# Two-layer trunk with attention, feed-forward, gated recurrence and routed experts

A Trainium2 kernel in raw Bass, and a series of changes to it. Each change is traced through the code, then its result is given.

SP streams weight tiles into a ring of `SLOTS` slots, and each engine runs its own instruction stream, ordered only by explicit semaphores. PE multiplies and transposes into eight PSUM banks, ACT and DVE evacuate them, and the two banks of `PAIR` alternate under `pair_full` and `pair_free`. The recurrence keeps, per head, one state for each of the first three chunks, built by DVE from PE's key-value products. In the expert loop, four trips of two experts, PE gathers tokens with `pick`, runs gate, up and down products over seven groups, and scatters the previous expert's `ye` through `put`, which DVE adds into `y_t`. A second pass of the expert loop runs only when `flag` says that an expert was given more than `CAP` tokens.

## The inputs

The reference program's inputs, by name, type and shape:

~~~text
x: float32 [1, 256, 1024]
c: float32 [1, 1024]
positions: int32 [1, 256]
ada_w: float32 [2, 1024, 6144]
ada_b: float32 [2, 6144]
ln_g: float32 [2, 2, 1024]
ln_b: float32 [2, 2, 1024]
attn_w_in: float32 [1, 1024, 3072]
attn_w_out: float32 [1, 1024, 1024]
rec_w_in: float32 [1, 1024, 4096]
rec_lb_logits: float32 [2, 1024]
rec_norm_w: float32 [1, 1024]
rec_w_out: float32 [1, 1024, 1024]
ffn_w_gate: float32 [1, 1024, 2816]
ffn_w_up: float32 [1, 1024, 2816]
ffn_w_down: float32 [1, 2816, 1024]
router_w: float32 [1, 1024, 8]
moe_w_gate: float32 [1, 8, 1024, 3584]
moe_w_up: float32 [1, 8, 1024, 3584]
moe_w_down: float32 [1, 8, 3584, 1024]
~~~

## The kernel

This version passes the check below. Parts that the changes do not touch are left out, as marked.

~~~python
from contextlib import ExitStack
import numpy as np
import concourse.bass as bass
from concourse import mybir
ALU = mybir.AluOpType
ACT = mybir.ActivationFunctionType
AX = mybir.AxisListType
F32 = mybir.dt.float32
I32 = mybir.dt.int32
U32 = mybir.dt.uint32
U8 = mybir.dt.uint8
BF16 = mybir.dt.bfloat16
P = 128
D = 1024
SEQ = 256
NT = SEQ // P
KD = D // P
W = 512
NH = 8
HD = 128
ROPE = HD // 4
HALF = ROPE // 2
ROPE_THETA = 500000.0
CHUNK = 64
D_FF = 2816
NE = 8
D_FFE = 3584
DEPTH = 2
ALPHA = (2.0 * DEPTH) ** 0.25
LN_EPS = 1e-5
RMS_EPS = 1e-6
CAP = 128
SLOTS = 7
SCALE = HD ** -0.5
MASKED = -3.0e38
FGROUPS = [(g * W, min(W, D_FF - g * W)) for g in range(-(-D_FF // W))]
EGROUPS = D_FFE // W
ADA_UNITS = 6 * D // W
UNITS_PER_EXPERT = 3 * EGROUPS
ADA_IN_FFN = [3, 2, 2, 2, 3, 2]
ADA_STEPS = [k for n in ADA_IN_FFN for k in (n - n // 2, n // 2)]
TWO_PI = 2.0 * np.pi
# ... lines 43 to 45 left out
ROUND = 1.5 * 2.0 ** 23
PI_F = float(np.float32(3.1415925))
def plan_stream():
    s = [("ada", j) for j in range(4)]
    s += [("qkv", 0), ("qkv", 1), ("ada", 4), ("qkv", 2), ("ada", 5), ("qkv", 3), ("ada", 6),
          ("qkv", 4), ("ada", 7), ("qkv", 5), ("ada", 8), ("ada", 9), ("wo", 0), ("wo", 1)]
    a = 10
    for g in range(len(FGROUPS)):
        s += [("gate", g), ("up", g), ("down", g)]
        s += [("ada", a + i) for i in range(ADA_IN_FFN[g])]
        a += ADA_IN_FFN[g]
    assert a == DEPTH * ADA_UNITS
    s += [("rec", n) for n in range(8)] + [("rwo", 0), ("rwo", 1)]
    return s
STREAM = plan_stream()
UNIT_AT = {u: i for i, u in enumerate(STREAM)}
MOE0 = len(STREAM)
PE_RANK, ADA_RANK = {}, {}
# ... lines 64 to 67 left out
def expert_units():
    s = [("gate", 0), ("up", 0)]
    for g in range(1, EGROUPS):
        s += [("gate", g), ("up", g), ("down", g - 1)]
    return s + [("down", EGROUPS - 1)]
EXPERT_UNITS = expert_units()
EXPERT_AT = {u: i for i, u in enumerate(EXPERT_UNITS)}
def trunk_kernel(nc, x, c, positions, ada_w, ada_b, ln_g, ln_b, attn_w_in, attn_w_out, rec_w_in,
                 rec_lb_logits, rec_norm_w, rec_w_out, ffn_w_gate, ffn_w_up, ffn_w_down, router_w,
                 moe_w_gate, moe_w_up, moe_w_down, out):
    with ExitStack() as ctx:
        def sb(name, shape, dt=F32):
            return ctx.enter_context(nc.sbuf_tensor(name, shape, dt))
        def sem(name):
            return ctx.enter_context(nc.semaphore(name))
# ... lines 83 to 110 left out
        sm = sb("sm", [P, 2, 8])
        last = sb("last", [P, 2, NH, 4])
        rms = sb("rms", [P, NT, 2, NH])
        wr = sb("wr", [P, KD, NE])
# ... lines 115 to 121 left out
        bank = [ctx.enter_context(nc.psum_tensor(f"bank{i}", [P, W], F32)) for i in range(8)]
        PAIR = bank[0:2]
        GATE_B, UP_B, TURN_B, SMALL_B = bank[0:4]
        Y_B = bank[4:8]
# ... lines 126 to 141 left out
        intra = flat_d[:, 0:2 * SEQ].rearrange("p (b s) -> p b s", b=2)
        states = flat_d[:, 2 * SEQ:2 * SEQ + 6 * HD].rearrange("p (b j n) -> p b j n", b=2, j=3)
        y_flat = y_t[:, :, :].rearrange("p t d -> p (t d)")
        diags = [y_flat[:, 0:D], flat_d[:, 0:D], y_flat[:, 0:D],
                 big_a[:, :, :].rearrange("p k s -> p (k s)")[:, D:2 * D]]
        kv_products = [TURN_B[:, 0:P], SMALL_B[:, 0:P], TURN_B[:, P:2 * P]]
        ue_f = big_a[:, :, :].rearrange("p k s -> p (k s)").rearrange("p (b k s) -> p b k s", b=2, k=KD)
        slot_filled = [sem(f"slot_filled{i}") for i in range(SLOTS)]
# ... lines 150 to 179 left out
        gate_full = sem("gate_full")
        silu_ready = sem("silu_ready")
        up_full = sem("up_full")
        h_ready = sem("h_ready")
        hturn_full = sem("hturn_full")
        hf_ready = sem("hf_ready")
        recturn_full = sem("recturn_full")
        recturn_read = sem("recturn_read")
# ... lines 188 to 212 left out
        moe_sems = [{k: sem(f"{k}_{p}") for k in (
            "picks_ready", "pick_full", "ue_ready", "gate_full", "silu_ready", "up_full", "h_ready",
            "hturn_full", "hf_ready", "down_done", "ye_ready", "put_ready", "put_full", "put_added")} for p in range(2)]
        def wide(s):
            return ring[:, s, :].rearrange("p (k n) -> p k n", n=W)
        def tall(s):
            return ring[:, s, :].rearrange("p (k n) -> p k n", n=D)
        def columns(w, lo, n):
            return w.rearrange("(k p) n -> p k n", p=P)[:, :, lo:lo + n]
        def prologue_source(kind, a):
            if kind == "ada":
                return wide, W, columns(ada_w[a // ADA_UNITS], a % ADA_UNITS * W, W)
            if kind in ("qkv", "wo", "rec", "rwo"):
                w = {"qkv": attn_w_in, "wo": attn_w_out, "rec": rec_w_in, "rwo": rec_w_out}[kind]
                return wide, W, columns(w[0], a * W, W)
            lo, n = FGROUPS[a]
            if kind == "down":
                return tall, n // P, ffn_w_down[0, lo:lo + n, :].rearrange("(k p) n -> p k n", p=P)
            return wide, n, columns((ffn_w_gate if kind == "gate" else ffn_w_up)[0], lo, n)
        block = ctx.enter_context(nc.Block())
        def arrived(eng, i):
            eng.wait_ge(slot_filled[i % SLOTS], 16 * (i // SLOTS + 1))
            return i % SLOTS
# ... lines 236 to 241 left out
        def pair_claim(pe, n):
            if n >= 2:
                pe.wait_ge(pair_free, n - 1)
            return PAIR[n % 2]
        def used(i):
            kind, a = STREAM[i]
            if kind == "ada":
                return ada_summed, a + 1
            if kind == "qkv":
                first = {4: PAIR_AT["v0"], 5: PAIR_AT["v1"]}.get(a, PAIR_AT["qk"] + NT * a)
                return pair_full, first + NT
            if kind == "rec":
                return pair_full, PAIR_AT["rec"] + NT * (a + 1)
            if kind in ("wo", "rwo"):
                return y_full, (4 if kind == "rwo" else 0) + NT * (a + 1)
            return {"gate": gate_full, "up": up_full, "down": down_done}[kind], NT * (a + 1)
        EXPERT_DONE = {"gate": "gate_full", "up": "up_full", "down": "down_done"}
        @block.sync
        def _(sp):
# ... lines 261 to 267 left out
            def load_expert_unit(e, i):
                kind, g = EXPERT_UNITS[i]
                s = (MOE0 + i) % SLOTS
                if kind == "down":
                    w = moe_w_down[0].rearrange("e (k p) n -> p e k n", p=P)
                    src = w[:, bass.ds(e, 1), 4 * g:4 * g + 4, :]
                    dst = tall(s)
                else:
                    w = (moe_w_gate if kind == "gate" else moe_w_up)[0].rearrange("e (k p) n -> p e k n", p=P)
                    src = w[:, bass.ds(e, 1), :, g * W:(g + 1) * W]
                    dst = wide(s)
                sp.dma_start(dst, src.rearrange("p e k n -> p (e k) n")).then_inc(slot_filled[s], 16)
            def wait_expert_unit_used(me, e, i):
                kind, g = EXPERT_UNITS[i]
                sp.wait_ge(me[EXPERT_DONE[kind]], e * EGROUPS + (g + 1))
            def expert_weights(p):
                me = moe_sems[p]
# ... lines 285 to 308 left out
            def step(ins):
                n[0] += 1
                ins.then_inc(pool_step, 1)
            def settled():
                pool.wait_ge(pool_step, n[0])
# ... lines 314 to 342 left out
        def _(act):
            pair = [0]
            def pair_take():
                act.wait_ge(pair_full, pair[0] + 1)
                pair[0] += 1
                return PAIR[(pair[0] - 1) % 2]
# ... lines 349 to 358 left out
            def modulate(layer, vec):
                act.wait_ge(ada_cols_read, ADA_UNITS * layer + 2 * (vec + 2))
                for t in range(NT):
                    for half in range(2):
                        b = pair_take()
                        for j in range(4):
                            k = 4 * half + j
                            ins = act.activation(u_f[:, k, t * P:(t + 1) * P], b[:, j * P:(j + 1) * P], ACT.Identity,
                                                 scale=modc[:, layer, (vec + 1) * KD + k:(vec + 1) * KD + k + 1],
                                                 bias=modc[:, layer, vec * KD + k:vec * KD + k + 1])
                        ins.then_inc(pair_free, 1)
            def empty(dst, func=ACT.Copy, **kw):
                b = pair_take()
                act.activation(dst, b[:, 0:dst.free_size()], func, **kw).then_inc(pair_free, 1)
            def take_gate_row():
                for half in range(2):
                    empty(gate_row[:, half * W:(half + 1) * W])
            def load_ln_rows(layer, sub):
                act.dma_start(g_row, ln_g[layer, sub, :].partition_broadcast(P)).then_inc(ln_rows, 16)
                act.dma_start(b_row, ln_b[layer, sub, :].partition_broadcast(P)).then_inc(ln_rows, 16)
            def deviations(stage):
                for t in range(NT):
                    act.wait_ge(var_ready, NT * stage + t + 1)
                    act.activation(stat[:, t, 14:15], stat[:, t, 13:14], ACT.Sqrt).then_inc(std_ready, 1)
# ... lines 383 to 400 left out
            for h in range(NH + 2):
# ... lines 402 to 411 left out
                if 1 <= h <= NH:
                    act.wait_ge(turn_full, h)
                    if h >= 3:
                        act.wait_ge(head_full, h - 2)
                    act.activation(probs_f[:, (h - 1) % 2, :], TURN_B[:, 0:3 * P], ACT.Copy).then_inc(turn_free, 1)
                if h >= 2:
                    act.wait_ge(head_full, h - 1)
# ... lines 419 to 423 left out
            FSTEPS = len(FGROUPS) * NT
            for s in range(FSTEPS + 1):
                if s < FSTEPS:
                    width = FGROUPS[s // NT][1]
                    act.wait_ge(gate_full, s + 1)
                    if s >= 1:
                        act.wait_ge(hturn_full, s)
                    act.activation(h_t[:, 0:width], GATE_B[:, 0:width], ACT.Silu).then_inc(silu_ready, 1)
                if s >= 1:
                    width = FGROUPS[(s - 1) // NT][1]
                    act.wait_ge(hturn_full, s)
                    act.activation(h_f[:, 0:width // P, :].rearrange("p k s -> p (k s)"), TURN_B[:, 0:width],
                                   ACT.Copy).then_inc(hf_ready, 1)
            take_gate_row()
            deviations(1)
            modulate(1, 0)
            for u in range(8):
                for t in range(NT):
                    i = NT * u + t
                    if u < 4:
# ... lines 444 to 446 left out
                        empty(dst, ACT.Silu if u < 2 else ACT.Sigmoid)
                    elif u < 6:
                        empty(v_t[:, t, (u - 4) * W:(u - 3) * W])
                    else:
# ... lines 451 to 453 left out
            act.wait_ge(gcum_ready, 1)
            act.activation(last[:, 1], last[:, 0], ACT.Exp).then_inc(expg_ready, 1)
            act.activation(buf_c[:], buf_d[:], ACT.Exp).then_inc(expg_ready, 1)
            act.wait_ge(expg_used, 1)
            act.activation(buf_c[:], buf_d[:], ACT.Exp, scale=-1.0).then_inc(expng_ready, 1)
            act.wait_ge(expng_ready, 1)
            for h in range(NH):
                for j in range(3):
                    cols = buf_d[:, h, j * CHUNK:(j + 1) * CHUNK]
                    act.activation(cols, cols, ACT.Exp, bias=last[:, 0, h, j:j + 1], scale=-1.0).then_inc(expst_ready, 1)
            for j in range(4):
                t, half = j // 2, j % 2
# ... lines 466 to 494 left out
            for t in range(NT):
                act.wait_ge(gap_ready, t + 1)
                act.activation(rt[:, t, 5, 2:3], rt[:, t, 5, 0:1], ACT.Exp).then_inc(gap_exp, 1)
            take_gate_row()
            def experts(p):
                me = moe_sems[p]
                def gathered(count, half, buffer):
                    act.wait_ge(me["pick_full"], count)
                    for j in range(4):
                        k = 4 * half + j
                        ins = act.activation(ue_f[:, buffer, k, :], SMALL_B[:, j * P:(j + 1) * P], ACT.Identity,
                                             scale=modc[:, 1, 4 * KD + k:4 * KD + k + 1],
                                             bias=modc[:, 1, 3 * KD + k:3 * KD + k + 1])
                    ins.then_inc(me["ue_ready"], 1)
                def turned(count):
                    act.wait_ge(me["hturn_full"], count)
                    act.activation(h_f[:].rearrange("p k s -> p (k s)"), TURN_B[:], ACT.Copy)\
                       .then_inc(me["hf_ready"], 1)
                for j in range(4):
                    empty(put_all[:, SEQ + j * W:SEQ + (j + 1) * W])
                for half in range(2):
                    gathered(half + 1, half, 0)
                with act.Fori(0, NE // 2) as pr:
                    for r in range(2):
                        for g in range(EGROUPS):
                            done = pr * (2 * EGROUPS) + (r * EGROUPS + g)
                            act.wait_ge(me["gate_full"], done + 1)
                            act.wait_ge(me["hturn_full"], done)
                            act.activation(h_t[:], GATE_B[:], ACT.Silu).then_inc(me["silu_ready"], 1)
                            if g >= 1:
                                turned(done)
                            if g in (2, 4):
                                half = g // 2 - 1
                                gathered(pr * 4 + (2 * r + 2 + half + 1), half, (r + 1) % 2)
                        turned(pr * (2 * EGROUPS) + (r + 1) * EGROUPS)
                        act.wait_ge(me["down_done"], pr * (2 * EGROUPS) + (r + 1) * EGROUPS)
                        for half in range(2):
                            act.activation(ye[:, half * W:(half + 1) * W], Y_B[half][:],
                                           ACT.Copy).then_inc(me["ye_ready"], 1)
            experts(0)
            act.wait_ge(flag_ready, 1)
            overflow = act.value_load(flag[0:1, 0:1], min_val=0, max_val=1)
            with act.If(overflow > 0):
                experts(1)
            deviations(3)
            for t in range(NT):
                act.wait_ge(x_ready, 3 * NT + t + 1)
                act.dma_start(out[0, t * P:(t + 1) * P, :], x_t[:, t, :]).then_inc(out_stored, 16)
            act.wait_ge(out_stored, 16 * NT)
        @block.tensor
        def _(pe):
            pair = [0]
            def claim():
                n, pair[0] = pair[0], pair[0] + 1
                return pair_claim(pe, n)
            def product(dst, lhs_f, t, slot, n=W):
                for k in range(KD):
                    ins = pe.matmul(dst[:, 0:n], lhs_f[:, k, t * P:(t + 1) * P], wide(slot)[:, k, 0:n],
                                    start=(k == 0), stop=(k == KD - 1))
                return ins
            def turn_four(dst, ins_of):
                for j in range(4):
                    ins = pe.transpose(dst[:, j * P:(j + 1) * P], ins_of(j), ident[:])
                return ins
            def add_partitions(a):
                if a:
                    pe.wait_ge(ada_cols_read, a)
                pe.wait_ge(ada_summed, a + 1)
                for j in range(4):
                    pe.matmul(SMALL_B[:, j:j + 1], acc[:, a % 2, j * P:(j + 1) * P], ones[:, 0:1], start=True, stop=False)
                    ins = pe.matmul(SMALL_B[:, j:j + 1], adab[:, j * P:(j + 1) * P],
                                    ident[0:DEPTH * ADA_UNITS, a:a + 1], start=False, stop=True)
                ins.then_inc(ada_cols_full, 1)
            def turn_x(stage, tiles=range(NT)):
                for t in tiles:
                    if stage:
                        pe.wait_ge(x_ready, NT * (stage - 1) + t + 1)
                    for half in range(2):
                        turn_four(claim(), lambda j: x_t[:, t, (4 * half + j) * P:(4 * half + j + 1) * P])\
                            .then_inc(pair_full, 1)
            def gate_row_product(stage):
                pe.wait_ge(diag_ready, stage + 1)
                for half in range(2):
                    pe.matmul(claim()[:], ones[:], diags[stage][:, half * W:(half + 1) * W],
                              start=True, stop=True).then_inc(pair_full, 1)
            pe.wait_ge(consts_ready, 1)
            pe.wait_ge(smalls_loaded, 16 * 6)
            pe.transpose(SMALL_B[:, 0:KD], c_rows, ident[0:KD, 0:KD])
            pe.transpose(SMALL_B[:, KD:3 * KD], lb_rows, ident[0:2 * KD, 0:2 * KD])
            pe.transpose(SMALL_B[:, 3 * KD:4 * KD], nw_rows, ident[0:KD, 0:KD]).then_inc(rows_turned, 1)
            pe.wait_ge(x_loaded, 16)
            turn_x(0, [0])
            pe.wait_ge(c_ready, 1)
            pe.wait_ge(rows_read, 1)
            for a in range(4):
                add_partitions(a)
            turn_x(0, [1])
            def project_qkv(u):
                s = arrived(pe, UNIT_AT["qkv", u])
                for t in range(NT):
                    product(claim(), u_f, t, s).then_inc(pair_full, 1)
            pe.wait_ge(pair_free, PAIR_AT["qk"])
            project_qkv(0)
            project_qkv(1)
            add_partitions(4)
            project_qkv(2)
            add_partitions(5)
            project_qkv(3)
            add_partitions(6)
            project_qkv(4)
            pe.wait_ge(rotated, NT)
            def turn_heads(first_column):
                for j in range(4):
                    turn_four(claim(), lambda i: tok[:, i % 2, first_column + (2 * j + i // 2) * P:
                                                     first_column + (2 * j + i // 2 + 1) * P]).then_inc(pair_full, 1)
            turn_heads(0)
            project_qkv(5)
            turn_heads(D)
            for a in (7, 8, 9):
# ... lines 614 to 616 left out
            for i in range(NH + 2):
# ... lines 618 to 621 left out
                if 1 <= i <= NH:
# ... lines 623 to 626 left out
                    for j in range(3):
                        ins = pe.transpose(TURN_B[:, j * P:(j + 1) * P], probs[:, h % 2, j * P:(j + 1) * P], ident[:])
                    ins.then_inc(turn_full, 1)
                if i >= 2:
# ... lines 631 to 639 left out
            for u in range(2):
                s = arrived(pe, UNIT_AT["wo", u])
                for t in range(NT):
                    product(Y_B[2 * t + u], o_f, t, s).then_inc(y_full, 1)
            turn_x(1)
            pe.wait_ge(pair_free, PAIR_AT["gate_row1"])
            ada = 10
            steps = len(FGROUPS) * NT
            for s in range(steps + 1):
# ... lines 649 to 653 left out
                if s < steps:
                    width = FGROUPS[g][1]
                    slot = arrived(pe, UNIT_AT["gate", g])
                    if s:
                        pe.wait_ge(silu_ready, s)
                    product(GATE_B, u_f, t, slot, width).then_inc(gate_full, 1)
                if s >= 1:
                    pe.wait_ge(h_ready, s)
                    if s >= 2:
                        pe.wait_ge(hf_ready, s - 1)
                    nk = FGROUPS[(s - 1) // NT][1] // P
                    for j in range(nk):
                        ins = pe.transpose(TURN_B[:, j * P:(j + 1) * P], h_t[:, j * P:(j + 1) * P], ident[:])
                    ins.then_inc(hturn_full, 1)
                if s < steps:
                    slot = arrived(pe, UNIT_AT["up", g])
                    product(UP_B, u_f, t, slot, width).then_inc(up_full, 1)
                else:
                    pe.wait_ge(silu_ready, steps)
                    gate_row_product(1)
                if s >= 1:
                    g, t = (s - 1) // NT, (s - 1) % NT
                    slot = arrived(pe, UNIT_AT["down", g])
                    pe.wait_ge(hf_ready, s)
                    if s <= NT:
                        pe.wait_ge(y_read, NT)
# ... lines 680 to 685 left out
                    ins.then_inc(down_done, 1)
            turn_x(2)
            pe.wait_ge(pair_free, PAIR_AT["rec"])
            def turn_stage(i):
                pe.wait_ge(pair_free, PAIR_AT["rec"] + i + 1)
                if i:
                    pe.wait_ge(recturn_read, i)
                src = h_t[:] if i % 2 == 0 else h_f[:].rearrange("p k s -> p (k s)")
                turn_four(TURN_B, lambda j: src[:, j * P:(j + 1) * P]).then_inc(recturn_full, 1)
            for u in range(8):
                s = arrived(pe, UNIT_AT["rec", u])
# ... lines 697 to 707 left out
            for i in range(NH + 1):
                if i < NH:
# ... lines 710 to 717 left out
                    for j in range(3):
                        rows = slice(j % 2 * CHUNK, (j % 2 + 1) * CHUNK)
                        ins = pe.matmul(kv_products[j], ks_t[rows, j // 2, h * P:(h + 1) * P],
                                        v_t[rows, j // 2, h * P:(h + 1) * P], start=True, stop=True)
                    ins.then_inc(kv_full, 1)
                if i >= 1:
# ... lines 724 to 727 left out
                    for t in range(NT):
                        b = Y_B[2 * t + h // 4]
                        for ch in range(2 * t, 2 * t + 2):
# ... lines 731 to 733 left out
                            if ch:
                                ins = pe.matmul(b[rows, hs], big_a[:, h, ch * CHUNK:(ch + 1) * CHUNK],
                                                states[:, h % 2, ch - 1, :], start=False, stop=True)
                        ins.then_inc(o_full, 1)
            for t in range(NT):
# ... lines 739 to 744 left out
            for u in range(2):
# ... lines 746 to 748 left out
                if u == 0:
                    gate_row_product(2)
            turn_x(3)
            pe.wait_ge(pair_free, PAIR_AT["gate_row3"])
            for t in range(NT):
                for k in range(KD):
                    ins = pe.matmul(TURN_B[:, t * NE:(t + 1) * NE], u_f[:, k, t * P:(t + 1) * P], wr[:, k, :],
                                    start=(k == 0), stop=(k == KD - 1))
            ins.then_inc(logits_full, 1)
            gate_row_product(3)
            pe.wait_ge(masks_ready, 1)
            mask = [rt[:, t, 6, :] for t in range(NT)]
            pe.matmul(SMALL_B[:, 0:NE], before[:], mask[0], start=True, stop=True)
            pe.matmul(SMALL_B[:, NE:2 * NE], before[:], mask[1], start=True, stop=False)
            pe.matmul(SMALL_B[:, NE:2 * NE], ones[:], mask[0], start=False, stop=True)
            pe.matmul(SMALL_B[:, 2 * NE:3 * NE], ones[:], mask[0], start=True, stop=False)
            pe.matmul(SMALL_B[:, 2 * NE:3 * NE], ones[:], mask[1], start=False, stop=True).then_inc(places_full, 1)
            def experts(p):
                me = moe_sems[p]
                def gather(e, half):
                    for j in range(4):
                        k = 4 * half + j
                        for t in range(NT):
                            ins = pe.matmul(SMALL_B[:, j * P:(j + 1) * P], x_t[:, t, k * P:(k + 1) * P],
                                            pick[:, bass.ds(e * SEQ + t * P, P)], start=(t == 0), stop=(t == NT - 1))
                    ins.then_inc(me["pick_full"], 1)
                def scatter(event):
                    pe.wait_ge(me["put_ready"], event + 1)
                    pe.wait_ge(me["ye_ready"], event * 2)
                    for n in range(4):
                        t, half = n // 2, n % 2
                        if n >= 2:
                            pe.wait_ge(me["put_added"], event * 4 + (n - 1))
                        elif n == 0:
                            pe.wait_ge(me["put_added"], event * 4)
                        pe.matmul(Y_B[2 + n % 2][:], put[:, t * P:(t + 1) * P], ye[:, half * W:(half + 1) * W],
                                  start=True, stop=True).then_inc(me["put_full"], 1)
                def turn_h(steps_done):
                    pe.wait_ge(me["h_ready"], steps_done)
                    pe.wait_ge(me["hf_ready"], steps_done - 1)
                    turn_four(TURN_B, lambda j: h_t[:, j * P:(j + 1) * P]).then_inc(me["hturn_full"], 1)
                pe.wait_ge(me["picks_ready"], 1)
                for j in range(4):
                    turn_four(claim(), lambda i: put_raw[:, (4 * j + i) * P:(4 * j + i + 1) * P]).then_inc(pair_full, 1)
                gather(0, 0)
                pe.wait_ge(me["ue_ready"], 1)
                gather(0, 1)
                pe.wait_ge(pair_free, PAIR_AT["turn_put"] + 4 * (p + 1))
                with pe.Fori(0, NE // 2) as pr:
                    for r in range(2):
                        def slot_of(kind, g):
                            i = EXPERT_AT[kind, g]
                            n = MOE0 + (p * NE + r) * UNITS_PER_EXPERT + i
                            pe.wait_ge(slot_filled[n % SLOTS],
                                       pr * (32 * UNITS_PER_EXPERT // SLOTS) + 16 * (n // SLOTS + 1))
                            return n % SLOTS
                        def down(g):
                            slot = slot_of("down", g)
                            pe.wait_ge(me["hf_ready"], pr * (2 * EGROUPS) + (r * EGROUPS + g + 1))
                            if g == 0:
                                pe.wait_ge(me["ye_ready"], pr * 4 + 2 * r)
                            for k in range(4):
                                for half in range(2):
                                    ins = pe.matmul(Y_B[half][:], h_f[:, k, :],
                                                    tall(slot)[:, k, half * W:(half + 1) * W],
                                                    start=(g == 0 and k == 0), stop=(g == EGROUPS - 1 and k == 3))
                            ins.then_inc(me["down_done"], 1)
                        pe.wait_ge(me["ue_ready"], pr * 4 + 2 * (r + 1))
                        for g in range(EGROUPS):
                            done = pr * (2 * EGROUPS) + (r * EGROUPS + g)
                            slot = slot_of("gate", g)
                            pe.wait_ge(me["silu_ready"], done)
                            product(GATE_B, ue_f[:, r], 0, slot).then_inc(me["gate_full"], 1)
                            if g >= 1:
                                turn_h(done)
                            slot = slot_of("up", g)
                            product(UP_B, ue_f[:, r], 0, slot).then_inc(me["up_full"], 1)
                            if g >= 1:
                                down(g - 1)
                            if g in (2, 4):
                                half = g // 2 - 1
                                pe.wait_ge(me["ue_ready"], pr * 4 + (2 * r + 2 + half))
                                gather(pr * 2 + (r + 1), half)
                        turn_h(pr * (2 * EGROUPS) + (r + 1) * EGROUPS)
                        scatter(pr * 2 + r)
                        down(EGROUPS - 1)
                scatter(NE)
            experts(0)
            pe.wait_ge(flag_ready, 1)
            overflow = pe.value_load(flag[0:1, 0:1], min_val=0, max_val=1)
            with pe.If(overflow > 0):
                experts(1)
        @block.vector
        def _(dve):
            n = [0]
            def step(ins):
                n[0] += 1
                ins.then_inc(dve_step, 1)
            def settled():
                dve.wait_ge(dve_step, n[0])
            dve.wait_ge(rows_turned, 1)
            dve.wait_ge(c_ready, 1)
            step(dve.tensor_copy(lbc[:, 0:2, :].rearrange("p l k -> p (l k)"), SMALL_B[:, KD:3 * KD]))
            dve.tensor_copy(normc[:], SMALL_B[:, 3 * KD:4 * KD]).then_inc(rows_read, 1)
            def ada_unit(a):
                slot = arrived(dve, UNIT_AT["ada", a])
                if a >= 2:
                    dve.wait_ge(ada_cols_full, a - 1)
                dst = acc[:, a % 2, :]
# ... lines 858 to 865 left out
            def ada_read(a):
                layer, vec, half = a // ADA_UNITS, a % ADA_UNITS // 2, a % 2
                dve.wait_ge(ada_cols_full, a + 1)
                dve.tensor_scalar(modc[:, layer, vec * KD + 4 * half:vec * KD + 4 * half + 4], SMALL_B[:, 0:4],
                                  0.0 if vec % 3 == 0 else 1.0, None, ALU.add).then_inc(ada_cols_read, 1)
            def make_diag(stage):
                layer, vec = stage // 2, 2 + 3 * (stage % 2)
                dve.wait_ge(ada_cols_read, layer * ADA_UNITS + 2 * vec + 2)
                for k in range(KD):
                    ins = dve.tensor_scalar(diags[stage][:, k * P:(k + 1) * P], ident[:],
                                            modc[:, layer, vec * KD + k:vec * KD + k + 1], None, ALU.mult)
                ins.then_inc(diag_ready, 1)
# ... lines 878 to 1009 left out
            for s in range(len(FGROUPS) * NT):
                width = FGROUPS[s // NT][1]
                dve.wait_ge(silu_ready, s + 1)
                dve.wait_ge(up_full, s + 1)
                dve.tensor_tensor(h_t[:, 0:width], h_t[:, 0:width], UP_B[:, 0:width], ALU.mult).then_inc(h_ready, 1)
# ... lines 1015 to 1023 left out
            for i in range(4 * NT):
                u, t = i // NT, i % NT
                dve.wait_ge(recturn_full, i + 1)
                dst = (big_a if u < 2 else buf_b)[:, u % 2 * 4:u % 2 * 4 + 4, t * P:(t + 1) * P]
                dve.tensor_copy(dst, TURN_B[:].rearrange("p (k s) -> p k s", k=4)).then_inc(recturn_read, 1)
            dve.wait_ge(recturn_read, 4 * NT)
            for k in range(KD):
# ... lines 1031 to 1037 left out
            settled()
            dve.tensor_copy(last[:, 0], buf_d[:].rearrange("p h (j c) -> p h j c", c=CHUNK)[:, :, :, CHUNK - 1])\
               .then_inc(gcum_ready, 1)
            dve.wait_ge(expg_ready, 2)
            dve.tensor_tensor(big_a[:], big_a[:], buf_c[:], ALU.mult).then_inc(expg_used, 1)
            dve.wait_ge(expng_ready, 1)
            dve.tensor_tensor(buf_c[:], buf_b[:], buf_c[:], ALU.mult).then_inc(decs_ready, 1)
            dve.wait_ge(expst_ready, 3 * NH)
            dve.wait_ge(decs_ready, 1)
            dve.tensor_tensor(buf_b[:, :, 0:3 * CHUNK], buf_b[:, :, 0:3 * CHUNK], buf_d[:, :, 0:3 * CHUNK], ALU.mult)\
               .then_inc(decs_ready, 1)
            dve.wait_ge(decs_ready, 2)
            dve.memset(intra, 0.0).then_inc(decs_ready, 1)
            dve.wait_ge(decs_ready, 3)
            for h in range(NH):
                r = h % 2
                if h >= 2:
                    dve.wait_ge(o_full, NT * (h - 1))
                dve.wait_ge(pair_full, PAIR_AT["intra"] + h + 1)
                dve.copy_predicated(intra[:, r, :], keep[:].rearrange("p t c -> p (t c)"),
                                    PAIR[(PAIR_AT["intra"] + h) % 2][:, 0:SEQ]).then_inc(pair_free, 1)
                dve.wait_ge(kv_full, h + 1)
                step(dve.tensor_copy(states[:, r, 0, :], kv_products[0]))
                for j in (1, 2):
                    settled()
                    ins = dve.scalar_tensor_tensor(out=states[:, r, j, :], in0=states[:, r, j - 1, :],
                                                   scalar=last[:, 1, h, j:j + 1], in1=kv_products[j],
                                                   op0=ALU.mult, op1=ALU.add)
                    if j == 1:
                        step(ins)
                ins.then_inc(states_ready, 1)
            dve.wait_ge(o_ready, 2 * NT)
            for t in range(NT):
                dve.wait_ge(sq_ready, 2 * (t + 1))
                step(dve.tensor_reduce(rms[:, t, 0, :], tok[:, t, D:2 * D].rearrange("p (h d) -> p h d", d=HD),
                                       AX.X, ALU.add))
                settled()
                dve.tensor_scalar(rms[:, t, 0, :], rms[:, t, 0, :], 1.0 / HD, RMS_EPS, ALU.mult, ALU.add)\
                   .then_inc(msq_ready, 1)
            for t in range(NT):
                dve.wait_ge(rms_ready, t + 1)
                step(dve.reciprocal(rms[:, t, 0, :], rms[:, t, 1, :]))
                settled()
                heads = tok[:, t, 0:D].rearrange("p (h d) -> p h d", d=HD)
                step(dve.tensor_tensor(heads, heads, rms[:, t, 0, :].unsqueeze(2).to_broadcast([P, NH, HD]), ALU.mult))
                settled()
                dve.tensor_tensor(tok[:, t, 0:D], tok[:, t, 0:D], y_t[:, t, :], ALU.mult).then_inc(o_gated, 1)
            dve.wait_ge(o_gated, NT)
            make_diag(2)
            norm(2)
            dve.wait_ge(logits_full, 1)
            make_diag(3)
            step(dve.tensor_copy(rt[:, :, 0, :], TURN_B[:, 0:NT * NE].rearrange("p (t e) -> p t e", t=NT)))
            settled()
            for t in range(NT):
# ... lines 1093 to 1104 left out
                settled()
                step(dve.reciprocal(w[:, 4:5], w[:, 3:4]))
                settled()
                step(dve.tensor_tensor(w[:, 5:6], w[:, 2:3], w[:, 4:5], ALU.mult))
                step(dve.tensor_scalar(comb, first, w[:, 4:5], None, ALU.mult))
                settled()
                step(dve.scalar_tensor_tensor(out=comb, in0=second, scalar=w[:, 5:6], in1=comb,
                                              op0=ALU.mult, op1=ALU.add))
                ins = dve.tensor_tensor(mask, first, second, ALU.add)
                if t < NT - 1:
                    step(ins)
            ins.then_inc(masks_ready, 1)
            settled()
            dve.wait_ge(places_full, 1)
            step(dve.tensor_copy(rt[:, :, 0, :], SMALL_B[:, 0:NT * NE].rearrange("p (t e) -> p t e", t=NT)))
            step(dve.tensor_reduce(over[:, 0:1], SMALL_B[:, NT * NE:(NT + 1) * NE], AX.X, ALU.max))
            settled()
            dve.tensor_scalar(flag[:], over[:, 0:1], float(CAP), None, ALU.is_gt).then_inc(flag_ready, 1)
            step(dve.memset(y_t[:], 0.0))
            step(dve.memset(pick[:, NE * SEQ:(NE + 1) * SEQ], 0.0))
            step(dve.memset(put_all[:, 0:SEQ], 0.0))
            step(dve.memset(ye, 0.0))
            settled()
            def experts(p):
                me = moe_sems[p]
                for e in range(NE):
                    for t in range(NT):
                        cols = slice(e * SEQ + t * P, e * SEQ + (t + 1) * P)
                        slots = iota[:, p * CAP:(p + 1) * CAP]
                        dve.tensor_scalar(pick[:, cols], slots, rt[:, t, 0, e:e + 1], rt[:, t, 6, e:e + 1],
                                          ALU.is_equal, ALU.mult)
                        ins = dve.tensor_scalar(put_raw[:, cols], slots, rt[:, t, 0, e:e + 1], rt[:, t, 7, e:e + 1],
                                                ALU.is_equal, ALU.mult)
                ins.then_inc(me["picks_ready"], 1)
                def next_put(event):
                    dve.wait_ge(me["put_full"], event * 4)
                    dve.tensor_copy(put, put_all[:, bass.ds(event * SEQ, SEQ)]).then_inc(me["put_ready"], 1)
                def add_outputs(event):
                    dve.wait_ge(me["put_added"], event * 4)
                    for i in range(4):
                        t, half = i // 2, i % 2
                        dve.wait_ge(me["put_full"], event * 4 + (i + 1))
                        dst = y_t[:, t, half * W:(half + 1) * W]
                        dve.tensor_tensor(dst, dst, Y_B[2 + i % 2][:], ALU.add).then_inc(me["put_added"], 1)
                dve.wait_ge(pair_free, PAIR_AT["turn_put"] + 4 * (p + 1))
                with dve.Fori(0, NE // 2) as pr:
                    for r in range(2):
                        for g in range(EGROUPS):
                            done = pr * (2 * EGROUPS) + (r * EGROUPS + g)
                            dve.wait_ge(me["silu_ready"], done + 1)
                            dve.wait_ge(me["up_full"], done + 1)
                            dve.tensor_tensor(h_t[:], h_t[:], UP_B[:], ALU.mult).then_inc(me["h_ready"], 1)
                            if g == 3:
                                next_put(pr * 2 + r)
                        add_outputs(pr * 2 + r)
                next_put(NE)
                add_outputs(NE)
                dve.wait_ge(me["put_added"], 4 * (NE + 1))
            experts(0)
            overflow = dve.value_load(flag[0:1, 0:1], min_val=0, max_val=1)
            with dve.If(overflow > 0):
                experts(1)
            norm(3)
_INS = ["x", "c", "positions", "ada_w", "ada_b", "ln_g", "ln_b", "attn_w_in", "attn_w_out", "rec_w_in",
        "rec_lb_logits", "rec_norm_w", "rec_w_out", "ffn_w_gate", "ffn_w_up", "ffn_w_down", "router_w",
        "moe_w_gate", "moe_w_up", "moe_w_down"]
def kernel(**inputs):
    import concourse.bacc as bacc
    from concourse.bass_utils import run_bass_kernel_spmd
    nc = bacc.Bacc("TRN2", target_bir_lowering=False, num_devices=1)
    arrays, args = {}, []
    for name in _INS:
        a = np.ascontiguousarray(inputs[name])
        arrays[f"in_{name}"] = a
        args.append(nc.dram_tensor(f"in_{name}", a.shape, mybir.dt.from_np(a.dtype), kind="ExternalInput").ap())
    out = nc.dram_tensor("out", (1, SEQ, D), F32, kind="ExternalOutput").ap()
    trunk_kernel(nc, *args, out)
    r = run_bass_kernel_spmd(nc, [arrays], core_ids=[0])
    return r.results[0]["out"]
~~~

## The check

Each version is built for the chip and then run in the instruction-level simulator with its race detector on. The run must end, and the outputs must be finite and agree with the reference within bounds. A version can fail by a data race (a PSUM bank conflict among them), a semaphore race, a deadlock, NaN or inf, wrong values, a read of memory that it has not written, or a refusal by the build. The simulator fills memory that was never written with NaN and refuses most reads of bytes that still belong to an earlier tile.

## Change 1, to the kernel above

~~~diff
--- before.py
+++ after.py
@@ -514,6 +514,7 @@
                     empty(put_all[:, SEQ + j * W:SEQ + (j + 1) * W])
                 for half in range(2):
                     gathered(half + 1, half, 0)
+                act.sem_inc(me["ye_ready"], 1)
                 with act.Fori(0, NE // 2) as pr:
                     for r in range(2):
                         for g in range(EGROUPS):
@@ -779,13 +780,10 @@
                         t, half = n // 2, n % 2
                         if n >= 2:
                             pe.wait_ge(me["put_added"], event * 4 + (n - 1))
-                        elif n == 0:
-                            pe.wait_ge(me["put_added"], event * 4)
                         pe.matmul(Y_B[2 + n % 2][:], put[:, t * P:(t + 1) * P], ye[:, half * W:(half + 1) * W],
                                   start=True, stop=True).then_inc(me["put_full"], 1)
-                def turn_h(steps_done):
+                def turn_h(steps_done, g):
                     pe.wait_ge(me["h_ready"], steps_done)
-                    pe.wait_ge(me["hf_ready"], steps_done - 1)
                     turn_four(TURN_B, lambda j: h_t[:, j * P:(j + 1) * P]).then_inc(me["hturn_full"], 1)
                 pe.wait_ge(me["picks_ready"], 1)
                 for j in range(4):
@@ -806,7 +804,7 @@
                             slot = slot_of("down", g)
                             pe.wait_ge(me["hf_ready"], pr * (2 * EGROUPS) + (r * EGROUPS + g + 1))
                             if g == 0:
-                                pe.wait_ge(me["ye_ready"], pr * 4 + 2 * r)
+                                pe.wait_ge(me["ye_ready"], pr * 4 + (2 * r + 1))
                             for k in range(4):
                                 for half in range(2):
                                     ins = pe.matmul(Y_B[half][:], h_f[:, k, :],
@@ -817,10 +815,11 @@
                         for g in range(EGROUPS):
                             done = pr * (2 * EGROUPS) + (r * EGROUPS + g)
                             slot = slot_of("gate", g)
-                            pe.wait_ge(me["silu_ready"], done)
+                            if g >= 1:
+                                pe.wait_ge(me["silu_ready"], done)
                             product(GATE_B, ue_f[:, r], 0, slot).then_inc(me["gate_full"], 1)
                             if g >= 1:
-                                turn_h(done)
+                                turn_h(done, g - 1)
                             slot = slot_of("up", g)
                             product(UP_B, ue_f[:, r], 0, slot).then_inc(me["up_full"], 1)
                             if g >= 1:
@@ -829,9 +828,10 @@
                                 half = g // 2 - 1
                                 pe.wait_ge(me["ue_ready"], pr * 4 + (2 * r + 2 + half))
                                 gather(pr * 2 + (r + 1), half)
-                        turn_h(pr * (2 * EGROUPS) + (r + 1) * EGROUPS)
+                        turn_h(pr * (2 * EGROUPS) + (r + 1) * EGROUPS, EGROUPS - 1)
                         scatter(pr * 2 + r)
                         down(EGROUPS - 1)
+                pe.wait_ge(me["ye_ready"], 2 * NE + 1)
                 scatter(NE)
             experts(0)
             pe.wait_ge(flag_ready, 1)
@@ -1137,15 +1137,14 @@
                                                 ALU.is_equal, ALU.mult)
                 ins.then_inc(me["picks_ready"], 1)
                 def next_put(event):
-                    dve.wait_ge(me["put_full"], event * 4)
                     dve.tensor_copy(put, put_all[:, bass.ds(event * SEQ, SEQ)]).then_inc(me["put_ready"], 1)
                 def add_outputs(event):
-                    dve.wait_ge(me["put_added"], event * 4)
                     for i in range(4):
                         t, half = i // 2, i % 2
                         dve.wait_ge(me["put_full"], event * 4 + (i + 1))
                         dst = y_t[:, t, half * W:(half + 1) * W]
                         dve.tensor_tensor(dst, dst, Y_B[2 + i % 2][:], ALU.add).then_inc(me["put_added"], 1)
+                    dve.wait_ge(me["put_added"], event * 4 + 4)
                 dve.wait_ge(pair_free, PAIR_AT["turn_put"] + 4 * (p + 1))
                 with dve.Fori(0, NE // 2) as pr:
                     for r in range(2):
@@ -1159,7 +1158,6 @@
                         add_outputs(pr * 2 + r)
                 next_put(NE)
                 add_outputs(NE)
-                dve.wait_ge(me["put_added"], 4 * (NE + 1))
             experts(0)
             overflow = dve.value_load(flag[0:1, 0:1], min_val=0, max_val=1)
             with dve.If(overflow > 0):
~~~

The change adds one ACT increment of `ye_ready` before the expert loop, shifts some waits on it, and drops or moves waits on `put_added`, `put_full`, `hf_ready` and `silu_ready`. Two things are to be checked: whether both halves of `ye` are written before each `scatter` reads them, and whether the remaining waits order every reuse of `put`, `Y_B`, `TURN_B` and `GATE_B`.

Call the expert E. ACT adds 1 to `ye_ready` before the loop and 2 per expert, so both halves of expert E-1 bring it to 2E + 1. `down` at `g == 0` waits for `pr * 4 + (2 * r + 1)`, which is 2E + 1, ahead of that expert's `scatter`. ACT's next increments need `down_done` from the later `down(EGROUPS - 1)`, so nothing else can fill the count. `scatter(NE)` follows a wait for 17, which is 1 + 16. Every read of `ye` comes after both writes.

For `put`, `add_outputs` of E-1 waits for `put_full` 4E and then `put_added` 4E before `next_put` of E. `scatter` needs `put_ready` E + 1, so `Y_B[2]` and `Y_B[3]` have been read; the kept waits cover n 2 and 3. `Y_B[0]` and `Y_B[1]` rest on 2E + 1.

For `TURN_B`, the `down` preceding each `turn_h` but a pass's first, whose dropped wait was for 0, waited for `hf_ready` at `steps_done - 1`, 7E across experts. For `GATE_B` at g 0, the closing `turn_h` waited for `h_ready` 7E, and DVE's multiply behind it waited for `silu_ready` 7E. Each reuse is ordered.

Verdict: it passes the check.

Result: the version passed the check.

## Change 2, to the kernel above

~~~diff
--- before.py
+++ after.py
@@ -1057,11 +1057,11 @@
                 dve.copy_predicated(intra[:, r, :], keep[:].rearrange("p t c -> p (t c)"),
                                     PAIR[(PAIR_AT["intra"] + h) % 2][:, 0:SEQ]).then_inc(pair_free, 1)
                 dve.wait_ge(kv_full, h + 1)
-                step(dve.tensor_copy(states[:, r, 0, :], kv_products[0]))
+                step(dve.tensor_copy(states[:, r, 0, :], TURN_B[:, 0:P]))
                 for j in (1, 2):
                     settled()
                     ins = dve.scalar_tensor_tensor(out=states[:, r, j, :], in0=states[:, r, j - 1, :],
-                                                   scalar=last[:, 1, h, j:j + 1], in1=kv_products[j],
+                                                   scalar=last[:, 1, h, j:j + 1], in1=TURN_B[:, j * P:(j + 1) * P],
                                                    op0=ALU.mult, op1=ALU.add)
                     if j == 1:
                         step(ins)
~~~

The change makes DVE take the three products for `states` from consecutive `P`-column slices of `TURN_B` rather than from `kv_products`. Two things are to be checked: whether the slice read for each `j` holds the product that PE's matmul for that `j` wrote, and whether `kv_full` and `states_ready` order each of these reads against the PE writes of the same columns.

PE writes the product of chunk j to `kv_products[j]`, and that list is `[TURN_B[:, 0:P], SMALL_B[:, 0:P], TURN_B[:, P:2 * P]]`. Chunk 0 lies in columns 0 to 127 of `TURN_B`, chunk 1 in `SMALL_B`, chunk 2 in columns 128 to 255 of `TURN_B`. The copy for chunk 0 still reads its own product. At j 1, `in1=TURN_B[:, j * P:(j + 1) * P]` reads columns 128 to 255, the product of chunk 2. At j 2 it reads columns 256 to 383, which none of the three matmuls writes. `turn_stage` filled all 512 columns earlier, so the content is finite but belongs to other work.

As for order, `kv_full` is raised by the third matmul, DVE waits for `h + 1` before the reads, and `states_ready` is raised by the last of them. The diff moves neither, so the fault is in the contents.

`states[:, r, 1, :]` and `states[:, r, 2, :]` are therefore wrong. PE multiplies `states[:, h % 2, ch - 1, :]` into the head outputs for `ch` 2 and 3, so sequence rows from 128 onward receive wrong sums.

Verdict: it gives wrong values.

Result: the version gave wrong values.

~~~text
output 0 (1, 256, 1024): relative error 1.469e-01 (under 2e-2 is asked for); farthest at (0, 192, 681): 2.1284306049346924 for -1.6144577264785767
~~~

## Change 3, to the kernel above

~~~diff
--- before.py
+++ after.py
@@ -1124,7 +1124,6 @@
             step(dve.memset(pick[:, NE * SEQ:(NE + 1) * SEQ], 0.0))
             step(dve.memset(put_all[:, 0:SEQ], 0.0))
             step(dve.memset(ye, 0.0))
-            settled()
             def experts(p):
                 me = moe_sems[p]
                 for e in range(NE):
~~~

The change removes DVE's `settled()` between the four zeroing memsets and the definition of the vector engine's `experts`. Two things are to be checked: whether the zeros in `put_all` and `y_t` are complete before `next_put` and `add_outputs` read them on DVE, and whether the zeros in `ye` and `pick` are complete before `scatter` and `gather` read them on PE.

Behind the four memsets DVE issues 8 × 2 × 2 = 32 `tensor_scalar` instructions, and the last raises `picks_ready`. The zeros of `put_all` are first read by `next_put(0)` at `g == 3`, those of `y_t` by `add_outputs(0)`. Before either, DVE's multiplies wait for `silu_ready`; ACT's Silu waits for `gate_full`; PE's gate product stands behind `pe.wait_ge(me["picks_ready"], 1)`. DVE has thus waited, through PE and ACT, on its own 32nd `tensor_scalar`. The Trainium skill's page "VectorE: DVE Perf Modes" says that a semaphore or one intervening DVE op removes the stale same-engine read, and both are present.

On PE, `scatter(0)` reads `ye` with a `ye_ready` wait for 0, which orders nothing, and `gather` for index 8 reads the zeroed columns of `pick`. Both follow the `picks_ready` wait. Its increment belongs to an instruction behind all four memsets, and the Trainium skill's page "TensorE: Matmul & The Clock Gate" calls DVE's queue strict FIFO. `scatter(0)` also waits for `put_ready` 1, raised later still. Both places hold without `settled()`.

Verdict: it passes the check.

Result: the version passed the check.

## Change 4, on top of change 1

~~~diff
--- before.py
+++ after.py
@@ -520,7 +520,8 @@
                         for g in range(EGROUPS):
                             done = pr * (2 * EGROUPS) + (r * EGROUPS + g)
                             act.wait_ge(me["gate_full"], done + 1)
-                            act.wait_ge(me["hturn_full"], done)
+                            if g >= 1:
+                                act.wait_ge(me["hturn_full"], done)
                             act.activation(h_t[:], GATE_B[:], ACT.Silu).then_inc(me["silu_ready"], 1)
                             if g >= 1:
                                 turned(done)
@@ -775,7 +776,6 @@
                     ins.then_inc(me["pick_full"], 1)
                 def scatter(event):
                     pe.wait_ge(me["put_ready"], event + 1)
-                    pe.wait_ge(me["ye_ready"], event * 2)
                     for n in range(4):
                         t, half = n // 2, n % 2
                         if n >= 2:
~~~

The change skips ACT's `hturn_full` wait before the Silu at `g` equal to 0 and removes the `ye_ready` wait at the head of `scatter`. Two things are to be checked: whether PE has finished turning the previous `h_t` before that Silu overwrites it, and whether another `ye_ready` wait places both ACT writes of `ye` before every `scatter` that reads them.

Call the expert E. The Silu at g 0 overwrites the `h_t` that PE turned in the closing `turn_h` of expert E-1, which brings `hturn_full` to 7E. After the groups of expert E-1, and before its two copies, ACT ran `turned(pr * (2 * EGROUPS) + (r + 1) * EGROUPS)`, whose first line is `act.wait_ge(me["hturn_full"], count)` with count 7E. That wait stands earlier in ACT's own stream and has the same count as the skipped one. For E of 0 the skipped wait was for 0, and from g 1 on the wait stays, so no Silu meets an `h_t` still being turned.

`ye_ready` receives 1 before the loop and 2 per expert. In the version it starts from, `down` at `g == 0` waits for `pr * 4 + (2 * r + 1)`, which is 2E + 1, and PE issues it before `scatter(pr * 2 + r)`. Expert E's own copies need `down_done` 7(E + 1), raised after that `scatter`, so 2E + 1 means both halves of E-1. `scatter(NE)` stands behind a wait for `2 * NE + 1`, 17 of 17. In the first pass `scatter(0)` reads zeros settled before `put_ready` 1; in a second pass it reads copies that the first pass's wait for 17 covered. The removed wait for 2E was weaker than these.

Verdict: it passes the check.

Result: the version passed the check.

## Change 5, to the kernel above

~~~diff
--- before.py
+++ after.py
@@ -514,6 +514,7 @@
                     empty(put_all[:, SEQ + j * W:SEQ + (j + 1) * W])
                 for half in range(2):
                     gathered(half + 1, half, 0)
+                act.sem_inc(me["ye_ready"], 1)
                 with act.Fori(0, NE // 2) as pr:
                     for r in range(2):
                         for g in range(EGROUPS):
~~~

The change adds one ACT increment of `ye_ready` before the expert loop and leaves every wait on that semaphore as printed. Two things are to be checked: whether the `ye_ready` wait in `down` at `g == 0` guarantees that ACT has read both `Y_B[0]` and `Y_B[1]`, and whether the `ye_ready` wait in `scatter` guarantees that both halves of `ye` are written.

ACT now adds 1 to `ye_ready` before the loop and then 1 per half, half 0 first. Call the expert E. `down` at `g == 0` waits for 2E, which 1 + (2E - 1) reaches with the copy out of `Y_B[1]` still outstanding. That `down`, however, is issued in group 1, behind `pe.wait_ge(me["silu_ready"], done)` with done at 7E + 1. The Silu that supplies this count stands behind both copies in ACT's queue, which the Trainium skill's page "TensorE: Matmul & The Clock Gate" calls strict FIFO. `Y_B[1]` has been read.

The same Silu precedes every `scatter` inside the loop. After the loop no Silu follows, so against ACT's copies `scatter(NE)` has only its own `ye_ready` wait, `event * 2` = 16. All copies together bring the count to 17, so 16 is reached when half 0 of expert 7 is written. PE's last `hf_ready` wait, 56, is met before those copies, and `put_ready` 9 comes from DVE, which does not wait for them.

Matmul n 0 reads half 0 and is ordered. Matmul n 1 reads `ye[:, half * W:(half + 1) * W]` with half 1, and nothing orders it after ACT's write of that half: a data race.

Verdict: it fails with a data race.

Result: the version failed with a data race.

~~~text
RaceCondition: Single-core race (core 0)
READ(arena) without proper synchronization with prior op WRITE(arena) which is Activation instruction #452, but this READ is only synchronized with Activation instructions through #451.
Prior Instruction I-1132 : ACT Activation out=[dt.float32@arena_set+5120:[[6144, 128], [1, 512]]] in=[dt.float32@bank5_set:[[512, 128], [1, 512]], 0, 1, 0] func=ActivationFunctionType.Copy  update:S[ye_ready_0]++1
Current Instruction I-3500 :  PE Matmult out=[dt.float32@bank7_set:[[512, 128], [1, 512]]] in=[dt.float32@arena_set+5120:[[6144, 128], [1, 512]], dt.float32@arena_set+5632:[[6144, 128], [1, 128]]] start_tensor_calc=True stop_tensor_calc=True tile_size=(128, 128) tile_position=(0, 0)  update:S[put_full_0]++1
~~~
